# A change to a kernel

A Trainium2 kernel in raw Bass. Each change is traced through the code before it is run; then its result is given, and at the end why.

## The inputs

From the reference program:

~~~python
D_MODEL = 1024
BATCH = 1
SEQ = 256
DEPTH = 1
CHUNK = 64
CONV_W = D_MODEL // 2
CONV_K = 3
N_HEADS = 8
HEAD_DIM = 64
ATT_W = N_HEADS * HEAD_DIM
IDX_HEADS = 4
IDX_DIM = 64
IDX_TOPK = 256
IDX_SCALE = (IDX_HEADS * IDX_DIM) ** -0.5
SPLIT_SIZES = (CONV_W, CONV_W, CONV_W,
               ATT_W, ATT_W, ATT_W,
               IDX_HEADS * IDX_DIM, IDX_DIM, IDX_HEADS,
               D_MODEL, D_MODEL)
IN_W = sum(SPLIT_SIZES)
N_EXPERTS = 32
TOP_K = 4
D_FF = D_MODEL
SWIGLU_LIMIT = 7.0
SWIGLU_ALPHA = 1.702
EXPERT_BLOCK = 256
EPS = 1e-6
kernel_name = 'hybrid_conv_dsa_moe_adaln_block'
_drawn_inputs = setup_inputs
def setup_inputs(seed: int = 0) -> dict:
    key = jax.random.key(seed)
    ks = jax.random.split(key, 20)
    f32 = jnp.float32
    def dense(k, shape, fan_in):
        return jax.random.normal(k, shape, f32) * fan_in ** -0.5
    def gain(k, shape):
        return 1.0 + 0.1 * jax.random.normal(k, shape, f32)
    def bias(k, shape, s):
        return s * jax.random.normal(k, shape, f32)
    L = DEPTH
    return {
        'x': jax.random.normal(ks[0], (BATCH, SEQ, D_MODEL), f32),
        'c': jax.random.normal(ks[1], (BATCH, D_MODEL), f32),
        'w_ada': dense(ks[2], (L, D_MODEL, 6 * D_MODEL), D_MODEL),
        'b_ada': bias(ks[3], (L, 6 * D_MODEL), 0.02),
        'norm1_g': gain(ks[4], (L, D_MODEL)),
        'w_in': dense(ks[5], (L, D_MODEL, IN_W), D_MODEL),
        'conv_w': dense(ks[6], (L, CONV_K, CONV_W), CONV_K),
        'q_norm_g': gain(ks[7], (L, HEAD_DIM)),
        'k_norm_g': gain(ks[8], (L, HEAD_DIM)),
        'w_conv_out': dense(ks[9], (L, CONV_W, D_MODEL), CONV_W),
        'w_attn_out': dense(ks[10], (L, ATT_W, D_MODEL), ATT_W),
        'w_o': dense(ks[11], (L, D_MODEL, D_MODEL), D_MODEL),
        'norm2_g': gain(ks[12], (L, D_MODEL)),
        'w_router': dense(ks[13], (L, D_MODEL, N_EXPERTS), D_MODEL),
        'b_router': bias(ks[14], (L, N_EXPERTS), 0.01),
        'w_gate_up': dense(ks[15], (L, N_EXPERTS, D_MODEL, 2 * D_FF), D_MODEL),
        'b_gate_up': bias(ks[16], (L, N_EXPERTS, 2 * D_FF), 0.02),
        'w_down': dense(ks[17], (L, N_EXPERTS, D_FF, D_MODEL), D_FF),
        'b_down': bias(ks[18], (L, N_EXPERTS, D_MODEL), 0.02),
    }
def setup_inputs(seed=0):
    import zlib
    import numpy as np
    out = dict(_drawn_inputs(seed))
    spreads = {}
    factors = {'q_norm_g': 3.949, 'k_norm_g': 4.021, 'b_router': 3.2, 'b_gate_up': 8.0, 'b_down': 8.0}
    for name, (base, spread) in spreads.items():
        noise = np.random.default_rng([zlib.crc32(name.encode()), seed]).standard_normal(out[name].shape)
        drawn = base * np.exp(spread * noise) if base else spread * noise
        out[name] = __import__('jax').numpy.asarray(drawn.astype(out[name].dtype))
    for name, factor in factors.items():
        out[name] = (out[name] * factor).astype(out[name].dtype)
    return out
~~~

## The kernel

This version passes the check below. Parts that the changes do not touch are left out, as marked.

~~~python
from contextlib import ExitStack
import concourse.bass as bass
from concourse import mybir
F32 = mybir.dt.float32
BF16 = mybir.dt.bfloat16
I32 = mybir.dt.int32
U32 = mybir.dt.uint32
ALU = mybir.AluOpType
ACT = mybir.ActivationFunctionType
AX_X = mybir.AxisListType.X
P = 128
D = 1024
T = 256
NT = T // P
KC = D // P
CONV = 512
HEADS = 8
HD = 64
# ... lines 19 to 22 left out
EXPERTS = 32
ROUTE = 4
# ... lines 25 to 28 left out
EPS = 1e-6
# ... lines 30 to 32 left out
BANK = 512
# ... lines 34 to 48 left out
JOBS = (["qi", "kiwi", "q0", "q1", "k0", "k1", "v0", "v1", "xin0", "xin1", "gc0", "gc1", "mod4", "mod5", "gb0", "gb1",
         "mod6", "mod7", "ga0", "ga1", "ga2", "ga3", "mod8", "mod9", "gB0", "gB1", "gB2", "gB3", "mod10", "mod11"]
        + [f"pa{n}" for n in range(4)] + [f"pb{n}" for n in range(4)] + [f"wo{n}" for n in range(4)])
JOB = {name: i for i, name in enumerate(JOBS)}
UNITS = 2 * 4
FIRST_UNIT_JOB = JOB["xin0"]
def hybrid_block(nc, x, c, w_ada, b_ada, norm1_g, w_in, conv_w, q_norm_g, k_norm_g, w_conv_out, w_attn_out, w_o,
                 norm2_g, w_router, b_router, w_gate_up, b_gate_up, w_down, b_down, out):
    with ExitStack() as ctx:
        def sb(name, shape, dt=F32):
            return ctx.enter_context(nc.sbuf_tensor(name, shape, dt))
        def sem(name):
            return ctx.enter_context(nc.semaphore(name))
        ps = ctx.enter_context(nc.psum_tensor("ps", [P, 8, BANK], F32))
        ring = sb("ring", [P, RING, SLOT])
        xs = sb("xs", [P, NT, D])
        modacc = sb("modacc", [P, 2, D])
        featT = sb("featT", [P, 2048])
        work = sb("work", [P, 4096])
        g1_row = sb("g1_row", [P, D])
        a2_row = sb("a2_row", [P, D])
        sh2_row = sb("sh2_row", [P, D])
        g2_row = sb("g2_row", [P, D])
        prod = sb("prod", [P, BANK])
        iota = sb("iota", [P, T])
        ident = sb("ident", [P, P])
# ... lines 75 to 80 stand in the diff
        br = sb("br", [1, EXPERTS])
        vec = sb("vec", [P, 64])
        rank = sb("rank", [P, NT, EXPERTS])
        gate = sb("gate", [P, NT, EXPERTS])
        counts = sb("counts", [1, EXPERTS], I32)
# ... lines 86 to 91 left out
        v_tok = ov[:, 6144:7168].rearrange("p (i n) -> p i n", i=NT)
        yA = ov[:, 4096:5120].rearrange("p (c t) -> p c t", t=T)
        qT = ov[:, 7168:8192].rearrange("p (c t) -> p c t", t=T)
        kT = ov[:, 8192:9216].rearrange("p (c t) -> p c t", t=T)
        qiT = ov[:, 9216:9728].rearrange("p (c t) -> p c t", t=T)
        kiT = ov[:, 9728:9984]
        gains = ov[:, 9984:10112].rearrange("p (a d) -> p a d", a=2)
# ... lines 99 to 107 stand in the diff
        am = work[:, 1536:2048].rearrange("p (i s) -> p i s", i=NT)
        sq = work[:, 2048:2560]
        lg = work[:, 2048:3072].rearrange("p (b h s) -> p b h s", b=2, h=2)
        pT = work[:, 3072:4096].rearrange("p (b h s t) -> p b h s t", b=2, h=2, s=2)
        h2 = work[:, 0:2048].rearrange("p (i n) -> p i n", i=NT)
        bd = work[0:EXPERTS, 2048:3072]
        bias3 = work[0:96, 3072:4096].bitcast(BF16)
        bias_raw = modacc[0:96, :, :].rearrange("p i n -> p (i n)")
        part = [modacc[:, 0, :].bitcast(BF16).rearrange("p (i n) -> p i n", i=NT),
                modacc[:, 1, :].bitcast(BF16).rearrange("p (i n) -> p i n", i=NT),
                g1_row[:, :].bitcast(BF16).rearrange("p (i n) -> p i n", i=NT)]
        gT = prod[0:EXPERTS, 0:T]
# ... lines 120 to 133 left out
        silu_c = vec[:, 0:8]
# ... lines 135 to 138 left out
        ms = vec[:, 40:42]
        rstd = vec[:, 42:44]
# ... lines 141 to 143 left out
        hs = sb("hs", [P, 32])
        rt = sb("rt", [P, 64])
# ... lines 146 to 154 stand in the diff
        x_in = sem("x_in")
# ... lines 156 to 163 stand in the diff
        consts = sem("consts")
        dve_step = sem("dve_step")
# ... lines 166 to 175 left out
        mod_summed = sem("mod_summed")
# ... lines 177 to 179 left out
        job_done = sem("job_done")
# ... lines 181 to 201 left out
        x1_ready = sem("x1_ready")
        sumsq2 = sem("sumsq2")
        ms2_done = sem("ms2_done")
        std2_done = sem("std2_done")
        h2_ready = sem("h2_ready")
        h2_T = sem("h2_T")
        h2T_dve = sem("h2T_dve")
        h2T_act = sem("h2T_act")
        part0 = sem("part0")
        rest0 = sem("rest0")
        part1 = sem("part1")
        parts_ready = sem("parts_ready")
        router_done = sem("router_done")
        top_ready = sem("top_ready")
        top_exp = sem("top_exp")
        mask_b_ready = sem("mask_b_ready")
        gates_ready = sem("gates_ready")
        rank_done = sem("rank_done")
        gate_T = sem("gate_T")
        gT_ready = sem("gT_ready")
# ... lines 222 to 238 left out
        main_sems = (onehot_ready, sg_ready, gathered, xg_ready, gu_done, glu_ready, lin_ready, prod_ready,
# ... lines 240 to 247 left out
        GLU, LIN, AUX, YB = 4, 5, 6, 7
        MORE_PASSES = range(1, T // SLOTS)
        def slot(item):
            return ring[:, ITEM[item] % FRONT_RING, :]
# ... lines 252 to 254 left out
        def turns(eng, body):
            body(0, 0)
            with eng.Fori(0, (EXPERTS - 2) // 3) as group:
                for j in range(3):
                    body(1 + j, group)
            body(EXPERTS - 1, 0)
# ... lines 261 to 266 stand in the diff
                    if was[0] == "ada":
                        sp.wait_ge(ada_steps, KC * (was[1] + 1))
                    else:
                        sp.wait_ge(w_used, PE_ITEMS.index(was) + 1)
# ... lines 271 to 286 left out
            def load_expert(first, group):
# ... lines 288 to 306 left out
                if first == 0:
                    sp.wait_ge(merged, 4)
            turns(sp, load_expert)
            for i in range(NT):
                sp.wait_ge(fin_ready, i + 1)
                sp.dma_start(out[0, i * P:(i + 1) * P, :], xs[:, i, :]).then_inc(out_done, 16)
            sp.wait_ge(out_done, 16 * NT)
        @block.gpsimd
        def _(pool):
            pool.memset(ident[:], 0.0).then_inc(consts, 1)
# ... lines 317 to 325 stand in the diff
                               pattern=[[1, P]], channel_multiplier=-1).then_inc(consts, 1)
# ... lines 327 to 339 stand in the diff
            pool.wait_ge(gu_bias_in, 48)
            pool.wait_ge(pv_done, UNITS)
            n = 0
            for r in range(3):
                rs = slice(32 * r, 32 * r + 32)
                for step in range(r + 1):
                    if step:
                        pool.tensor_tensor(bias_raw[rs, :], bias_raw[rs, :], bias3[rs, :], ALU.subtract)\
                            .then_inc(bias_steps, 1)
                        n += 1
                        pool.wait_ge(bias_steps, n)
# ... lines 351 to 356 stand in the diff
            def step(ins):
# ... lines 358 to 372 stand in the diff
            for i in range(NT):
                act.activation(featT[:, 0:D], xs[:, i, :], ACT.Square, accum_out=ms[:, i:i + 1]).then_inc(sumsq1, 1)
                act.wait_ge(sumsq1, i + 1)
            act.wait_ge(ms1_done, 1)
            act.activation(rstd[:, :], ms[:, :], ACT.Sqrt).then_inc(std1_done, 1)
            act.wait_ge(xT_done, 1)
            act.wait_ge(mod1_ready, 1)
# ... lines 380 to 385 stand in the diff
                act.activation(dst, ps[:, 4 + j % 2, :], func, scale=scale).then_inc(bank_read[j % 2], 1)
            def fold(ap):
                return ap.rearrange("p c t -> p (c t)")
            job_copy("qi", fold(qiT))
            j = JOB["kiwi"]
            act.wait_ge(job_done, j + 1)
            step(act.activation(kiT, ps[:, 5, 0:T], ACT.Copy))
            act.activation(vec[:, 32:40], ps[:, 5, T:T + 8], ACT.Copy, scale=IDX_SCALE).then_inc(bank_read[1], 1)
# ... lines 394 to 400 left out
                                   ACT.Relu).then_inc(relu_done, 1)
            for i in range(NT):
# ... lines 403 to 412 stand in the diff
                               ACT.Copy).then_inc(qkT_ready, 1)
            def softmax_exp(u):
                i, w = u // 4, P * (u // 4 + 1)
                act.wait_ge(max_ready, u + 1)
                for h in range(2):
                    act.activation(lg[:, u % 2, h, 0:w], lg[:, u % 2, h, 0:w], ACT.Exp, bias=neg_max[:, u % 2, h:h + 1],
                                   accum_out=row_sum[:, u % 2, h:h + 1]).then_inc(exp_done, 1)
# ... lines 420 to 432 left out
            for name in JOBS[FIRST_UNIT_JOB:JOB["pa0"]]:
# ... lines 434 to 451 left out
                    probs_T_copy(k // 2)
                if k % 2 == 0 and k // 2 < UNITS:
# ... lines 454 to 474 stand in the diff
                               bias=rt[:, 24 + i:25 + i], accum_out=rt[:, 26 + i:27 + i]).then_inc(top_exp, 1)
            def evacuate_gather(sems, dst, v):
                act.wait_ge(sems[2], v)
                act.activation(dst, ps[:, AUX, :], ACT.Copy).then_inc(sems[3], 1)
# ... lines 479 to 488 left out
            def expert(first, group):
# ... lines 490 to 500 left out
                if first < EXPERTS - 1:
                    evacuate_gather(main_sems, xg, e + 2)
                evacuate_transposes(main_sems, sgT, e + 1)
# ... lines 504 to 506 left out
        def _(dve):
            n_step = [0]
            def step(ins):
                n_step[0] += 1
# ... lines 511 to 524 stand in the diff
            dve.tensor_copy(small[:, 0:28], ps[:, 7, 0:28]).then_inc(rows_out, 1)
            dve.wait_ge(sig_c_done, 1)
            dve.wait_ge(rows_out, 1)
            dve.tensor_tensor(silu_c, small[:, 0:8], sig_c, ALU.mult).then_inc(silu_done, 1)
            dve.wait_ge(silu_done, 1)
            dve.wait_ge(sumsq1, 2)
            dve.tensor_scalar(ms[:, :], ms[:, :], 1.0 / D, EPS, ALU.mult, ALU.add).then_inc(ms1_done, 1)
# ... lines 532 to 546 left out
            for i in range(NT):
# ... lines 548 to 551 left out
                for h in range(1, IDX_HEADS):
                    ins = dve.scalar_tensor_tensor(out=s, in0=relu[:, h % 2, h // 2, 0:w], scalar=wi[:, i, h:h + 1],
# ... lines 554 to 613 left out
            for name in JOBS[FIRST_UNIT_JOB:JOB["pa0"]]:
                j = JOB[name]
                n = int(name[-1])
                bank = ps[:, 4 + j % 2, :]
# ... lines 618 to 649 left out
            for n in range(4):
# ... lines 651 to 654 left out
                dve.wait_ge(job_done, j + 1)
                dve.wait_ge(bank_read[jg % 2], jg // 2 + 1)
                dve.tensor_tensor(s, ps[:, 4 + j % 2, :], s, ALU.mult).then_inc(bank_read[j % 2], 1)
# ... lines 658 to 664 stand in the diff
                dve.wait_ge(job_done, j + 1)
                if n:
                    dve.wait_ge(x1_ready, n)
# ... lines 668 to 725 stand in the diff
                ins.then_inc(sems[0], 1)
            def build_scatter(sems, e, lo):
                for i in range(NT):
                    ins = dve.tensor_scalar(sg[:, i], iota[:, lo].unsqueeze(1).broadcast_to([P, 2, SLOTS]),
                                            rank[:, i, bass.ds(e, 1)], gate[:, i, bass.ds(e, 1)], ALU.is_equal, ALU.mult)
                ins.then_inc(sems[1], 1)
            def pick_expert(e):
                dve.tensor_copy(pick_e[0:96, :], pick[:, bass.ds(e, 1)].broadcast_to([96, SLOTS])).then_inc(pick_ready, 1)
            def swiglu(sems, v):
# ... lines 735 to 743 left out
                dve.tensor_tensor(act_v, lin, sig, ALU.mult).then_inc(sems[9], 1)
            def evacuate_y(sems, bank, dst, v):
                dve.wait_ge(sems[13], v)
# ... lines 747 to 755 stand in the diff
                e = dve.snap(first + 3 * group)
                count = dve.value_load(counts[0:1, bass.ds(e, 1)])
# ... lines 758 to 761 left out
                with dve.If(count > SLOTS):
                    with dve.Fori(1, T // SLOTS) as p:
                        with dve.If(count > p * SLOTS):
# ... lines 765 to 770 left out
                            evacuate_y(more_sems, AUX, y_o, v)
                            dve.reg_add(more, more, 1)
                buffers_free()
                if first < EXPERTS - 1:
                    build_onehot(main_sems, e + 1, first_places)
                build_scatter(main_sems, e, first_places)
# ... lines 777 to 782 stand in the diff
            for i in range(NT):
                for half in range(2):
                    cols = slice(half * BANK, (half + 1) * BANK)
                    step(dve.tensor_tensor(prod[:], ps[:, 2 * i + half, :], g2_row[:, cols], ALU.mult))
                    ins = dve.tensor_tensor(xs[:, i, cols], xs[:, i, cols], prod[:], ALU.add)
# ... lines 788 to 792 left out
        def _(pe):
# ... lines 794 to 796 left out
            def feature_job(name, cols, item, src=hT, kc=KC, m=BANK):
# ... lines 798 to 801 left out
                for n, at in enumerate(cols):
                    for k in range(kc):
                        ins = pe.matmul(ps[:, 4 + j % 2, n * T:(n + 1) * T], w[:, k, at:at + P], src[:, k, :],
                                        start=(k == 0), stop=(k == kc - 1))
# ... lines 806 to 813 stand in the diff
                for i in range(NT):
                    ins = pe.transpose(ps[:, k // 2, (k % 2) * T + i * P:(k % 2) * T + (i + 1) * P],
                                       xn[:, i, k * P:(k + 1) * P], ident[:])
            ins.then_inc(xT_done, 1)
            pe.wait_ge(rows_out, 1)
# ... lines 819 to 826 stand in the diff
            used = [0]
            block_last = {"kiwi": ("in", "idx"), "q1": ("in", "q"), "k1": ("in", "k"), "v1": ("in", "v"),
# ... lines 829 to 837 left out
            def job(name):
                j = JOB[name]
                bank = ps[:, 4 + j % 2, :]
# ... lines 841 to 843 left out
                elif name == "kiwi":
# ... lines 845 to 850 left out
                    for i in range(NT):
                        for k in range(KC):
                            ins = pe.matmul(bank[:, T + 4 * i:T + 4 * i + 4], hT[:, k, i * P:(i + 1) * P],
                                            w[:, k, WI - QI:WI - QI + 4], start=(k == 0), stop=(k == KC - 1),
                                            skip_group_check=True)
# ... lines 856 to 868 left out
                    finish(feature_job(name, (2 * m * P, (2 * m + 1) * P), item=("in", f"{name[:-1]}{n // 2}")))
                elif name[:3] == "mod":
# ... lines 871 to 878 stand in the diff
                        pe.nop().then_inc(mod_summed, 1)
                elif name[:2] in ("pa", "pb"):
                    if name == "pa0":
                        pe.wait_ge(bank_read[0], JOB["gb0"] // 2 + 1)
                        pe.wait_ge(bank_read[1], JOB["gb1"] // 2 + 1)
# ... lines 884 to 887 left out
                else:
                    i, half = n // 2, n % 2
# ... lines 890 to 904 left out
            for i in range(NT):
                w = P * (i + 1)
                for h in range(IDX_HEADS):
                    half = slice(64 * (h % 2), 64 * (h % 2) + 64)
# ... lines 909 to 919 left out
            def logits(u):
# ... lines 921 to 926 left out
                for h in range(2):
                    half = slice(64 * h, 64 * h + 64)
# ... lines 929 to 941 left out
            def values(u):
# ... lines 943 to 946 left out
                if u == 0:
                    pe.wait_ge(bank_read[1], JOB["v1"] // 2 + 1)
                for h in range(2):
                    for s in range(n):
                        head = 2 * hp + h
                        ins = pe.matmul(ps[64 * h:64 * h + 64, 7, (u % 2) * P:(u % 2) * P + P],
# ... lines 953 to 959 stand in the diff
                    values(k // 2 - 1)
                if k % 2 == 1 and k // 2 < UNITS:
# ... lines 962 to 1001 stand in the diff
                    n = 0
                    for h in part:
                        for i in range(NT):
                            ins = pe.matmul(ps[:, AUX, k * SLOTS:(k + 1) * SLOTS], h[:, i, k * P:(k + 1) * P],
                                            onehot[:, i, :], start=(n == 0), stop=(n == 5))
                            n += 1
                ins.then_inc(sems[2], 1)
            def wait_sixth(first, group, q):
# ... lines 1010 to 1012 left out
            def gate_up(sems, src, first, group, main):
                for j in range(2):
                    for bank, at in ((GLU, 0), (LIN, FF)):
                        pe.matmul(ps[64 * j:64 * j + 64, bank, :], pick_e[0:96, :],
                                  bias3[:, at + j * BANK:at + (j + 1) * BANK], start=True, stop=False,
                                  skip_group_check=True)
# ... lines 1019 to 1049 left out
            def scatter(sems, src, rows_t, v, last=False):
                pe.wait_ge(sems[14], v)
                pe.wait_ge(sems[12], v)
                for i in range(NT):
                    for j in range(2):
# ... lines 1055 to 1065 stand in the diff
                e = pe.snap(first + 3 * group)
                count = pe.value_load(counts[0:1, bass.ds(e, 1)])
                def operands_ready():
# ... lines 1069 to 1072 left out
                with pe.If(count > SLOTS):
                    with pe.Fori(1, T // SLOTS) as p:
                        with pe.If(count > p * SLOTS):
# ... lines 1076 to 1079 left out
                            gate_up(more_sems, xg_o, first, group, False)
                            turn_act(more_sems, v)
                            down(more_sems, AUX, first, group, False, v)
# ... lines 1083 to 1085 left out
                gate_up(main_sems, xg, first, group, True)
                if first < EXPERTS - 1:
# ... lines 1088 to 1095 stand in the diff
            turns(pe, expert)
            scatter(main_sems, y, sgT, EXPERTS, last=True).then_inc(acc_done, 1)
_INS = ['x', 'c', 'w_ada', 'b_ada', 'norm1_g', 'w_in', 'conv_w', 'q_norm_g', 'k_norm_g', 'w_conv_out', 'w_attn_out',
        'w_o', 'norm2_g', 'w_router', 'b_router', 'w_gate_up', 'b_gate_up', 'w_down', 'b_down']
# ... lines 1100 to 1114 left out
~~~

## The check

Each version is built for the chip and then run in the instruction-level simulator with its race detector on. The run must end, and the outputs must be finite and agree with the reference within bounds. A version can fail by a data race, a semaphore race, a deadlock, NaN or inf, wrong values, a read of memory that it has not written, or a refusal by the build. The simulator fills memory that was never written with NaN and refuses most reads of bytes that still belong to an earlier tile.

## Change 1, to the kernel above

~~~diff
--- before.py
+++ after.py
@@ -75,6 +75,7 @@
         ones = sb("ones", [P, P])
         before = sb("before", [P, P], BF16)
         ones_b = sb("ones_b", [P, P], BF16)
+        zeros_b = sb("zeros_b", [1, P], BF16)
         pick = sb("pick", [96, EXPERTS])
         small = sb("small", [P, 32])
         wr = sb("wr", [P, KC, EXPERTS])
@@ -99,9 +100,10 @@
         xinS = ov[:, 10112:11136].rearrange("p (c t) -> p c t", t=T)
         conv_u = ov[:, 11136:12168].rearrange("p (c t) -> p c t", t=T + 2)
         rows = prod[0:28, 0:P]
+        ada_bias = prod[32:44, :]
         hT = featT[:, :].rearrange("p (c t) -> p c t", t=T)
         mT = hT
-        h2T = hT
+        h2T = featT[:, :].rearrange("p (i k t) -> p i k t", i=NT, k=KC)
         relu = work[:, 0:1024].rearrange("p (b h t) -> p b h t", b=2, h=2)
         yB = work[:, 0:1024].rearrange("p (c t) -> p c t", t=T)
         score = work[:, 1024:1536].rearrange("p (i s) -> p i s", i=NT)
@@ -146,9 +148,9 @@
         lr = sb("lr", [P, NT, EXPERTS])
         idx8 = sb("idx8", [P, NT, 8], U32)
         m_b = sb("m_b", [P, NT, EXPERTS], BF16)
-        hit = work[:, 0:256].rearrange("p (i k e) -> p i k e", i=NT, k=ROUTE)
-        hit_g = work[:, 256:512].rearrange("p (i k e) -> p i k e", i=NT, k=ROUTE)
-        mask = work[:, 512:576].rearrange("p (i e) -> p i e", i=NT)
+        hit = prod[:, 0:256].rearrange("p (i k e) -> p i k e", i=NT, k=ROUTE)
+        hit_g = prod[:, 0:256].rearrange("p (i k e) -> p i k e", i=NT, k=ROUTE)
+        mask = prod[:, 256:320].rearrange("p (i e) -> p i e", i=NT)
         landed = [sem(f"landed{s}") for s in range(RING)]
         w_used = sem("w_used")
         ada_steps = sem("ada_steps")
@@ -156,8 +158,6 @@
         rows_in = sem("rows_in")
         small_in = sem("small_in")
         gains_in = sem("gains_in")
-        ada_bias_in = [sem(f"ada_bias_in{i}") for i in range(2)]
-        modacc_zero = sem("modacc_zero")
         down_bias_in = sem("down_bias_in")
         gu_bias_in = sem("gu_bias_in")
         bias_steps = sem("bias_steps")
@@ -261,6 +261,11 @@
         block = ctx.enter_context(nc.Block())
         @block.sync
         def _(sp):
+            sp.dma_start(rows[0:8, :], c.rearrange("b (k p) -> (b k) p", p=P)).then_inc(rows_in, 16)
+            sp.dma_start(rows[8:16, :], norm1_g.rearrange("b (k p) -> (b k) p", p=P)).then_inc(rows_in, 16)
+            sp.dma_start(rows[16:28, :], conv_w.rearrange("b j (k p) -> (b j k) p", p=P)).then_inc(rows_in, 16)
+            sp.dma_start(ada_bias, b_ada.rearrange("b (k n) -> (b k) n", n=BANK)).then_inc(rows_in, 16)
+            sp.dma_start(xs[:], x[0].rearrange("(i p) n -> p i n", p=P)).then_inc(x_in, 16)
             for i, (kind, n) in enumerate(STREAM):
                 if i >= FRONT_RING:
                     was = STREAM[i - FRONT_RING]
@@ -317,9 +322,10 @@
             pool.memset(ones[:], 1.0).then_inc(consts, 1)
             pool.memset(ones_b[:], 1.0).then_inc(consts, 1)
             pool.memset(pick[:], 0.0).then_inc(consts, 1)
+            pool.memset(zeros_b[:], 0.0).then_inc(consts, 1)
             pool.iota(iota[:], [[1, T]], base=0, channel_multiplier=0,
                       allow_small_or_imprecise_dtypes=True).then_inc(consts, 1)
-            pool.wait_ge(consts, 5)
+            pool.wait_ge(consts, 6)
             pool.affine_select(out=ident[:], in_=ident[:], compare_op=ALU.not_equal, fill=1.0, base=0,
                                pattern=[[-1, P]], channel_multiplier=1).then_inc(consts, 1)
             pool.affine_select(out=before[:], in_=ones_b[:], compare_op=ALU.is_gt, fill=0.0, base=0,
@@ -327,13 +333,7 @@
             for r in range(3):
                 pool.affine_select(out=pick[:], in_=pick[:], compare_op=ALU.not_equal, fill=1.0, base=-32 * r,
                                    pattern=[[-1, EXPERTS]], channel_multiplier=1).then_inc(consts, 1)
-                pool.wait_ge(consts, 8 + r)
-            for p in range(6):
-                if p >= 2:
-                    pool.wait_ge(mod_summed, p - 1)
-                pool.memset(modacc[:, p % 2, :], 0.0).then_inc(modacc_zero, 1)
-                pool.wait_ge(modacc_zero, p + 1)
-                pool.dma_start(modacc[0:1, p % 2, :], b_ada[0:1, p * D:(p + 1) * D]).then_inc(ada_bias_in[p % 2], 16)
+                pool.wait_ge(consts, 9 + r)
             pool.wait_ge(mod_summed, 6)
             for r in range(3):
                 pool.dma_start(bias_raw[32 * r:32 * r + 32, :], b_gate_up[0]).then_inc(gu_bias_in, 16)
@@ -351,6 +351,15 @@
                     pool.tensor_copy(bias3[rs, :], bias_raw[rs, :]).then_inc(bias_steps, 1)
                     n += 1
                     pool.wait_ge(bias_steps, n)
+            for i in range(NT):
+                pool.wait_ge(part0, i + 1)
+                pool.wait_ge(h2_T, i + 1)
+                pool.tensor_tensor(h2[:, i, :], h2[:, i, :], part[0][:, i, :], ALU.subtract).then_inc(rest0, 1)
+                pool.wait_ge(rest0, i + 1)
+                pool.wait_ge(part1, i + 1)
+                pool.wait_ge(x1_ready, 4)
+                pool.tensor_tensor(part[2][:, i, :], h2[:, i, :], part[1][:, i, :], ALU.subtract)\
+                    .then_inc(parts_ready, 1)
         @block.scalar
         def _(act):
             n_step = [0]
@@ -358,15 +367,6 @@
                 n_step[0] += 1
                 ins.then_inc(act_step, 1)
                 act.wait_ge(act_step, n_step[0])
-            act.dma_start(xs[:], x[0].rearrange("(i p) n -> p i n", p=P)).then_inc(x_in, 16)
-            act.dma_start(rows[0:8, :], c.rearrange("b (k p) -> (b k) p", p=P)).then_inc(rows_in, 16)
-            act.dma_start(rows[8:16, :], norm1_g.rearrange("b (k p) -> (b k) p", p=P)).then_inc(rows_in, 16)
-            act.dma_start(rows[16:28, :], conv_w.rearrange("b j (k p) -> (b j k) p", p=P)).then_inc(rows_in, 16)
-            act.dma_start(wr[:], w_router[0].rearrange("(k p) e -> p k e", p=P)).then_inc(small_in, 16)
-            act.dma_start(br[:], b_router[0:1, :]).then_inc(small_in, 16)
-            act.dma_start(a2_row[:], norm2_g[0:1, :].broadcast_to([P, D])).then_inc(small_in, 16)
-            act.dma_start(gains[:, 0, :], q_norm_g[0:1, :].broadcast_to([P, HD])).then_inc(gains_in, 16)
-            act.dma_start(gains[:, 1, :], k_norm_g[0:1, :].broadcast_to([P, HD])).then_inc(gains_in, 16)
             act.wait_ge(rows_out, 1)
             act.activation(sig_c, small[:, 0:8], ACT.Sigmoid).then_inc(sig_c_done, 1)
             act.wait_ge(x_in, 16)
@@ -380,6 +380,11 @@
             for k in range(4, KC):
                 act.activation(hT[:, k, :], ps[:, k // 2, (k % 2) * T:(k % 2 + 1) * T], ACT.Identity, bias=sh1[:, k:k + 1],
                                scale=a1[:, k:k + 1]).then_inc(hT_act, 1)
+            act.dma_start(wr[:], w_router[0].rearrange("(k p) e -> p k e", p=P)).then_inc(small_in, 16)
+            act.dma_start(br[:], b_router[0:1, :]).then_inc(small_in, 16)
+            act.dma_start(a2_row[:], norm2_g[0:1, :].broadcast_to([P, D])).then_inc(small_in, 16)
+            act.dma_start(gains[:, 0, :], q_norm_g[0:1, :].broadcast_to([P, HD])).then_inc(gains_in, 16)
+            act.dma_start(gains[:, 1, :], k_norm_g[0:1, :].broadcast_to([P, HD])).then_inc(gains_in, 16)
             def job_copy(name, dst, func=ACT.Copy, scale=1.0):
                 j = JOB[name]
                 act.wait_ge(job_done, j + 1)
@@ -403,10 +408,10 @@
                 job_copy(f"q{i}", q_tok[:, i, :])
             for i in range(NT):
                 job_copy(f"k{i}", k_tok[:, i, :])
-            for i in range(NT):
-                job_copy(f"v{i}", v_tok[:, i, :])
             act.wait_ge(head_ms, 1)
             act.activation(hs[:], hs[:], ACT.Sqrt).then_inc(head_std, 1)
+            for i in range(NT):
+                job_copy(f"v{i}", v_tok[:, i, :])
             for n, dst in enumerate((qT, qT, kT, kT)):
                 act.wait_ge(qk_T, n + 1)
                 act.activation(dst[:, :, (n % 2) * P:(n % 2) * P + P], ps[:, n, :].rearrange("p (c t) -> p c t", c=4),
@@ -454,21 +459,32 @@
                     softmax_exp(k // 2)
             act.wait_ge(pv_done, UNITS)
             act.dma_start(bd, b_down[0]).then_inc(down_bias_in, 16)
-            for i in range(NT):
+            def square_sum(i):
                 act.wait_ge(x1_ready, 2 * i + 2)
-                act.activation(ps[:, 6:8, :], xs[:, i, :].rearrange("p (b n) -> p b n", b=2), ACT.Square,
-                               accum_out=ms[:, i:i + 1]).then_inc(sumsq2, 1)
-                act.wait_ge(sumsq2, i + 1)
-            act.wait_ge(ms2_done, 1)
-            act.activation(rstd[:, :], ms[:, :], ACT.Sqrt).then_inc(std2_done, 1)
-            act.wait_ge(h2_ready, 2)
-            act.wait_ge(bias_steps, 9)
-            act.activation(part[0], h2, ACT.Copy).then_inc(part0, 1)
-            act.wait_ge(h2_T, 1)
-            for b in range(2, 4):
-                act.activation(fold(h2T[:, 2 * b:2 * b + 2, :]), ps[:, b, :], ACT.Copy).then_inc(h2T_act, 1)
-            act.wait_ge(rest0, 1)
-            act.activation(part[1], h2, ACT.Copy).then_inc(part1, 1)
+                act.activation(h2[:, i, :], xs[:, i, :], ACT.Square, accum_out=ms[:, i:i + 1]).then_inc(sumsq2, 1)
+            def root(i):
+                act.wait_ge(ms2_done, i + 1)
+                act.activation(rstd[:, i:i + 1], ms[:, i:i + 1], ACT.Sqrt).then_inc(std2_done, 1)
+            def h2T_copy(i):
+                act.wait_ge(h2_T, i + 1)
+                act.wait_ge(job_done, len(JOBS))
+                act.activation(h2T[:, i, 4:8, :], ps[:, 2 * i + 1, :].rearrange("p (k t) -> p k t", k=4), ACT.Copy)\
+                   .then_inc(h2T_act, 1)
+            def split(i):
+                act.wait_ge(h2_ready, i + 1)
+                if i == 0:
+                    act.wait_ge(bias_steps, 9)
+                act.activation(part[0][:, i, :], h2[:, i, :], ACT.Copy).then_inc(part0, 1)
+                act.wait_ge(rest0, i + 1)
+                act.activation(part[1][:, i, :], h2[:, i, :], ACT.Copy).then_inc(part1, 1)
+            square_sum(0)
+            root(0)
+            split(0)
+            square_sum(1)
+            h2T_copy(0)
+            root(1)
+            h2T_copy(1)
+            split(1)
             for i in range(NT):
                 act.wait_ge(top_ready, i + 1)
                 act.activation(rt[:, 16 + 4 * i:20 + 4 * i], rt[:, 8 * i:8 * i + 4], ACT.Exp,
@@ -511,14 +527,19 @@
                 ins.then_inc(dve_step, 1)
                 dve.wait_ge(dve_step, n_step[0])
             def ada_pair(p):
-                dve.wait_ge(ada_bias_in[p % 2], 16 * (p // 2 + 1))
+                if p >= 2:
+                    dve.wait_ge(mod_summed, p - 1)
                 for b in (2 * p, 2 * p + 1):
                     wait_landed(dve, ("ada", b))
                     acc = modacc[:, p % 2, (b % 2) * BANK:(b % 2 + 1) * BANK]
                     for k in range(KC):
-                        dve.scalar_tensor_tensor(out=acc, in0=slot(("ada", b))[:, k * BANK:(k + 1) * BANK],
-                                                 scalar=silu_c[:, k:k + 1], in1=acc, op0=ALU.mult,
-                                                 op1=ALU.add).then_inc(ada_steps, 1)
+                        w = slot(("ada", b))[:, k * BANK:(k + 1) * BANK]
+                        if k == 0:
+                            ins = dve.tensor_scalar(acc, w, silu_c[:, 0:1], None, ALU.mult)
+                        else:
+                            ins = dve.scalar_tensor_tensor(out=acc, in0=w, scalar=silu_c[:, k:k + 1], in1=acc,
+                                                           op0=ALU.mult, op1=ALU.add)
+                        ins.then_inc(ada_steps, 1)
                         dve.wait_ge(ada_steps, KC * b + k + 1)
             dve.memset(conv_u[:, :, 0:2], 0.0)
             dve.wait_ge(rows_T, 1)
@@ -658,7 +679,7 @@
                 dve.wait_ge(bank_read[j % 2], j // 2 + 1)
                 dve.tensor_tensor(m, m, s, ALU.add).then_inc(merged, 1)
             dve.wait_ge(bank_read[1], JOB["mod5"] // 2 + 1)
-            for n in range(4):
+            def residual(n):
                 i, half = n // 2, n % 2
                 j = JOB[f"wo{n}"]
                 cols = slice(half * BANK, (half + 1) * BANK)
@@ -668,58 +689,50 @@
                 dve.tensor_tensor(prod[:], ps[:, 4 + j % 2, :], g1_row[:, cols], ALU.mult).then_inc(bank_read[j % 2], 1)
                 dve.wait_ge(bank_read[j % 2], j // 2 + 1)
                 dve.tensor_tensor(xs[:, i, cols], xs[:, i, cols], prod[:], ALU.add).then_inc(x1_ready, 1)
-            dve.wait_ge(sumsq2, 2)
-            dve.tensor_scalar(ms[:, :], ms[:, :], 1.0 / D, EPS, ALU.mult, ALU.add).then_inc(ms2_done, 1)
-            dve.wait_ge(std2_done, 1)
-            step(dve.reciprocal(rstd[:, :], rstd[:, :]))
-            for i in range(NT):
+            def norm2_ms(i):
+                dve.wait_ge(sumsq2, i + 1)
+                dve.tensor_scalar(ms[:, i:i + 1], ms[:, i:i + 1], 1.0 / D, EPS, ALU.mult, ALU.add).then_inc(ms2_done, 1)
+            def norm2_rows(i):
+                dve.wait_ge(std2_done, i + 1)
+                step(dve.reciprocal(rstd[:, i:i + 1], rstd[:, i:i + 1]))
                 step(dve.scalar_tensor_tensor(out=h2[:, i, :], in0=xs[:, i, :], scalar=rstd[:, i:i + 1], in1=a2_row[:],
                                               op0=ALU.mult, op1=ALU.mult))
                 dve.tensor_tensor(h2[:, i, :], h2[:, i, :], sh2_row[:], ALU.add).then_inc(h2_ready, 1)
-            dve.wait_ge(h2_T, 1)
-            for b in range(2):
-                dve.tensor_copy(h2T[:, 2 * b:2 * b + 2, :].rearrange("p c t -> p (c t)"), ps[:, b, :])\
+            def h2T_copy(i):
+                dve.wait_ge(h2_T, i + 1)
+                dve.wait_ge(job_done, len(JOBS))
+                dve.tensor_copy(h2T[:, i, 0:4, :], ps[:, 2 * i, :].rearrange("p (k t) -> p k t", k=4))\
                    .then_inc(h2T_dve, 1)
-            dve.wait_ge(part0, 1)
-            dve.wait_ge(h2_ready, 2)
-            dve.tensor_tensor(h2, h2, part[0], ALU.subtract).then_inc(rest0, 1)
-            dve.wait_ge(rest0, 1)
-            dve.wait_ge(part1, 1)
-            dve.tensor_tensor(part[2], h2, part[1], ALU.subtract).then_inc(parts_ready, 1)
-            dve.wait_ge(parts_ready, 1)
-            dve.wait_ge(consts, 10)
-            dve.wait_ge(router_done, 1)
-            step(dve.tensor_copy(lr[:], ps[:, AUX, 0:NT * EXPERTS].rearrange("p (i e) -> p i e", i=NT)))
-            for i in range(NT):
+            idxf = rt[:, 28:36].rearrange("p (i k) -> p i k", i=NT)
+            def route(i):
+                dve.wait_ge(router_done, i + 1)
+                step(dve.tensor_copy(lr[:, i, :], ps[:, AUX + i, 0:EXPERTS]))
                 step(dve.max(rt[:, 8 * i:8 * i + 8], lr[:, i, :]))
                 dve.tensor_scalar(rt[:, 24 + i:25 + i], rt[:, 8 * i:8 * i + 1], -1.0, None, ALU.mult)\
                    .then_inc(top_ready, 1)
                 step(dve.max_index(idx8[:, i, :], rt[:, 8 * i:8 * i + 8], lr[:, i, :]))
-            step(dve.tensor_copy(rt[:, 28:36].rearrange("p (i k) -> p i k", i=NT), idx8[:, :, 0:ROUTE]))
-            idxf = rt[:, 28:36].rearrange("p (i k) -> p i k", i=NT)
-            for i in range(NT):
+                step(dve.tensor_copy(idxf[:, i, :], idx8[:, i, 0:ROUTE]))
                 step(dve.tensor_tensor(hit[:, i], iota[:, 0:EXPERTS].unsqueeze(1).broadcast_to([P, ROUTE, EXPERTS]),
                                        idxf[:, i, :].unsqueeze(2).broadcast_to([P, ROUTE, EXPERTS]), ALU.is_equal))
                 step(dve.tensor_reduce(mask[:, i, :], hit[:, i].rearrange("p k e -> p e k"), AX_X, ALU.add))
-            dve.tensor_copy(m_b[:], mask).then_inc(mask_b_ready, 1)
-            dve.wait_ge(top_exp, 2)
-            step(dve.reciprocal(rt[:, 26:28], rt[:, 26:28]))
-            for i in range(NT):
-                step(dve.tensor_scalar(rt[:, 16 + 4 * i:20 + 4 * i], rt[:, 16 + 4 * i:20 + 4 * i], rt[:, 26 + i:27 + i],
-                                       None, ALU.mult))
-                step(dve.tensor_tensor(hit_g[:, i], hit[:, i],
-                                       rt[:, 16 + 4 * i:20 + 4 * i].unsqueeze(2).broadcast_to([P, ROUTE, EXPERTS]),
-                                       ALU.mult))
-                dve.tensor_reduce(gate[:, i, :], hit_g[:, i].rearrange("p k e -> p e k"), AX_X, ALU.add)\
-                   .then_inc(gates_ready, 1)
+                dve.tensor_copy(m_b[:, i, :], mask[:, i, :]).then_inc(mask_b_ready, 1)
+            dve.wait_ge(consts, 11)
+            residual(0)
+            residual(1)
+            norm2_ms(0)
+            norm2_rows(0)
+            residual(2)
+            residual(3)
+            h2T_copy(0)
+            norm2_ms(1)
+            norm2_rows(1)
+            route(0)
+            h2T_copy(1)
+            route(1)
             dve.wait_ge(rank_done, 1)
-            step(dve.scalar_tensor_tensor(out=rank[:], in0=ps[:, YB, 0:NT * EXPERTS].rearrange("p (i e) -> p i e", i=NT),
+            step(dve.scalar_tensor_tensor(out=rank[:], in0=ps[:, GLU, 0:NT * EXPERTS].rearrange("p (i e) -> p i e", i=NT),
                                           scalar=1.0, in1=mask, op0=ALU.add, op1=ALU.mult))
             step(dve.tensor_scalar(rank[:], rank[:], -1.0, None, ALU.add))
-            step(dve.tensor_copy(counts[:], ps[0:1, YB, NT * EXPERTS:(NT + 1) * EXPERTS]))
-            dve.wait_ge(gate_T, 1)
-            dve.tensor_copy(gT, ps[0:EXPERTS, AUX, 128:128 + T]).then_inc(gT_ready, 1)
-            dve.wait_ge(gates_ready, 2)
             def build_onehot(sems, e, lo):
                 for i in range(NT):
                     ins = dve.tensor_scalar(onehot[:, i, :], iota[:, lo], rank[:, i, bass.ds(e, 1)], None, ALU.is_equal)
@@ -747,9 +760,21 @@
                 dve.tensor_copy(dst, ps[:, bank, :]).then_inc(sems[14], 1)
             first_places = slice(0, SLOTS)
             build_onehot(main_sems, 0, first_places)
+            step(dve.tensor_copy(counts[:], ps[0:1, GLU, NT * EXPERTS:(NT + 1) * EXPERTS]))
             pick_expert(0)
             dve.wait_ge(pick_ready, 1)
             dve.nop().then_inc(routed, 1)
+            dve.wait_ge(top_exp, NT)
+            step(dve.reciprocal(rt[:, 26:28], rt[:, 26:28]))
+            for i in range(NT):
+                step(dve.tensor_scalar(rt[:, 16 + 4 * i:20 + 4 * i], rt[:, 16 + 4 * i:20 + 4 * i], rt[:, 26 + i:27 + i],
+                                       None, ALU.mult))
+                step(dve.tensor_tensor(hit_g[:, i], hit[:, i],
+                                       rt[:, 16 + 4 * i:20 + 4 * i].unsqueeze(2).broadcast_to([P, ROUTE, EXPERTS]),
+                                       ALU.mult))
+                dve.tensor_reduce(gate[:, i, :], hit_g[:, i].rearrange("p k e -> p e k"), AX_X, ALU.add)\
+                   .then_inc(gates_ready, 1)
+            dve.wait_ge(gates_ready, 2)
             more = dve.alloc_register("dve_more")
             dve.reg_mov(more, 0)
             def expert(first, group):
@@ -777,6 +802,9 @@
                 swiglu(main_sems, e + 1)
                 if first < EXPERTS - 1:
                     pick_expert(e + 1)
+                if not first:
+                    dve.wait_ge(gate_T, 1)
+                    dve.tensor_copy(gT, ps[0:EXPERTS, YB, 0:T]).then_inc(gT_ready, 1)
                 evacuate_y(main_sems, YB, y, e + 1)
             turns(dve, expert)
             dve.wait_ge(acc_done, 1)
@@ -806,8 +834,8 @@
                 return ins
             def finish(ins):
                 ins.then_inc(job_done, 1)
-            pe.wait_ge(consts, 6)
-            pe.wait_ge(rows_in, 48)
+            pe.wait_ge(consts, 7)
+            pe.wait_ge(rows_in, 64)
             pe.transpose(ps[:, 7, 0:28], rows, ident[0:28, 0:28]).then_inc(rows_T, 1)
             pe.wait_ge(xn_ready, 2)
             for k in range(KC):
@@ -819,8 +847,11 @@
             for p in range(2):
                 pe.wait_ge(ada_steps, 2 * KC * (p + 1))
                 for k in range(KC):
-                    ins = pe.matmul(ps[:, 7, 32 + 8 * p + k:33 + 8 * p + k], modacc[:, p, k * P:(k + 1) * P],
-                                    ones[:, 0:1], start=True, stop=True)
+                    o = ps[:, 7, 32 + 8 * p + k:33 + 8 * p + k]
+                    b = 2 * p + k // 4
+                    pe.matmul(o, modacc[:, p, k * P:(k + 1) * P], ones[:, 0:1], start=True, stop=False)
+                    ins = pe.matmul(o, ada_bias[:, (k % 4) * P:(k % 4 + 1) * P], ident[32:44, 32 + b:33 + b],
+                                    start=False, stop=True)
                 ins.then_inc(mod_summed, 1)
             pe.wait_ge(hT_dve, 4)
             pe.wait_ge(hT_act, 4)
@@ -871,8 +902,10 @@
                     b = int(name[3:])
                     wait_bank(j)
                     pe.wait_ge(ada_steps, KC * (b + 1))
-                    ins = pe.matmul(bank, ones[:], modacc[:, (b // 2) % 2, (b % 2) * BANK:(b % 2 + 1) * BANK],
-                                    start=True, stop=True)
+                    pe.matmul(bank, ones[:], modacc[:, (b // 2) % 2, (b % 2) * BANK:(b % 2 + 1) * BANK],
+                              start=True, stop=False)
+                    ins = pe.matmul(bank, ident[32:44, 32 + b:33 + b].broadcast_to([12, P]), ada_bias,
+                                    start=False, stop=True)
                     finish(ins)
                     if b % 2:
                         pe.wait_ge(job_done, j + 1)
@@ -953,7 +986,7 @@
                                         v_tok[:, s, head * HD:(head + 1) * HD], pT[:, u % 2, h, s, :],
                                         start=(s == 0), stop=(s == n - 1), skip_group_check=True)
                 ins.then_inc(pv_done, 1)
-            for name in JOBS[FIRST_UNIT_JOB:]:
+            for name in JOBS[FIRST_UNIT_JOB:JOB["wo3"]]:
                 job(name)
                 k = JOB[name] - FIRST_UNIT_JOB
                 if k >= 2 and k % 2 == 0 and k // 2 - 1 < UNITS:
@@ -962,40 +995,50 @@
                     probs_transpose(k // 2)
                 if k % 2 == 0 and k // 2 < UNITS:
                     logits(k // 2)
+            def turn_h2(i):
+                pe.wait_ge(h2_ready, i + 1)
+                for k in range(KC):
+                    ins = pe.transpose(ps[:, 2 * i + k // 4, (k % 4) * P:(k % 4 + 1) * P],
+                                       h2[:, i, k * P:(k + 1) * P], ident[:])
+                ins.then_inc(h2_T, 1)
+            def router(i):
+                pe.wait_ge(h2T_dve, i + 1)
+                pe.wait_ge(h2T_act, i + 1)
+                o = ps[:, AUX + i, 0:EXPERTS]
+                for k in range(KC):
+                    pe.matmul(o, h2T[:, i, k, :], wr[:, k, :], start=(k == 0), stop=False)
+                pe.matmul(o, ones[0:1, :], br[:], start=False, stop=True).then_inc(router_done, 1)
+            turn_h2(0)
+            job("wo3")
             pe.wait_ge(job_done, len(JOBS))
             pe.nop().then_inc(w_used, 2)
-            for i in range(NT):
-                pe.wait_ge(h2_ready, i + 1)
-                for k in range(KC):
-                    ins = pe.transpose(ps[:, k // 2, (k % 2) * T + i * P:(k % 2) * T + (i + 1) * P],
-                                       h2[:, i, k * P:(k + 1) * P], ident[:])
-            ins.then_inc(h2_T, 1)
-            pe.wait_ge(h2T_dve, 2)
-            pe.wait_ge(h2T_act, 2)
             pe.wait_ge(small_in, 48)
-            for i in range(NT):
-                o = ps[:, AUX, i * EXPERTS:(i + 1) * EXPERTS]
-                for k in range(KC):
-                    pe.matmul(o, h2T[:, k, i * P:(i + 1) * P], wr[:, k, :], start=(k == 0), stop=False)
-                ins = pe.matmul(o, ones[0:1, :], br[:], start=False, stop=True)
-            ins.then_inc(router_done, 1)
-            pe.wait_ge(consts, 10)
-            pe.wait_ge(mask_b_ready, 1)
-            pe.matmul(ps[:, YB, 0:32], before[:], m_b[:, 0, :], start=True, stop=True)
-            pe.matmul(ps[:, YB, 32:64], ones_b[:], m_b[:, 0, :], start=True, stop=False)
-            pe.matmul(ps[:, YB, 32:64], before[:], m_b[:, 1, :], start=False, stop=True)
-            pe.matmul(ps[:, YB, 64:96], ones_b[:], m_b[:, 0, :], start=True, stop=False)
-            pe.matmul(ps[:, YB, 64:96], ones_b[:], m_b[:, 1, :], start=False, stop=True).then_inc(rank_done, 1)
-            pe.wait_ge(gates_ready, 2)
-            for i in range(NT):
-                ins = pe.transpose(ps[0:EXPERTS, AUX, 128 + i * P:128 + (i + 1) * P], gate[:, i, :], ident[:])
-            ins.then_inc(gate_T, 1)
-            pe.wait_ge(gT_ready, 1)
-            pe.wait_ge(down_bias_in, 16)
+            router(0)
+            turn_h2(1)
+            router(1)
+            pe.wait_ge(consts, 11)
             for i in range(NT):
                 for half in range(2):
-                    pe.matmul(ps[:, 2 * i + half, :], gT[:, i * P:(i + 1) * P], bd[:, half * BANK:(half + 1) * BANK],
-                              start=True, stop=False, skip_group_check=True)
+                    pe.matmul(ps[:, 2 * i + half, :], zeros_b[:], ones_b[0:1, 0:1].broadcast_to([1, BANK]), start=True,
+                              stop=False, skip_group_check=True)
+            pe.wait_ge(mask_b_ready, 2)
+            pe.matmul(ps[:, GLU, 0:32], before[:], m_b[:, 0, :], start=True, stop=True)
+            pe.matmul(ps[:, GLU, 32:64], ones_b[:], m_b[:, 0, :], start=True, stop=False)
+            pe.matmul(ps[:, GLU, 32:64], before[:], m_b[:, 1, :], start=False, stop=True)
+            pe.matmul(ps[:, GLU, 64:96], ones_b[:], m_b[:, 0, :], start=True, stop=False)
+            pe.matmul(ps[:, GLU, 64:96], ones_b[:], m_b[:, 1, :], start=False, stop=True).then_inc(rank_done, 1)
+            def turn_gates():
+                pe.wait_ge(gates_ready, 2)
+                for i in range(NT):
+                    ins = pe.transpose(ps[0:EXPERTS, YB, i * P:(i + 1) * P], gate[:, i, :], ident[:])
+                ins.then_inc(gate_T, 1)
+            def down_biases():
+                pe.wait_ge(gT_ready, 1)
+                pe.wait_ge(down_bias_in, 16)
+                for i in range(NT):
+                    for half in range(2):
+                        pe.matmul(ps[:, 2 * i + half, :], gT[:, i * P:(i + 1) * P], bd[:, half * BANK:(half + 1) * BANK],
+                                  start=False, stop=False, skip_group_check=True)
             def gather(sems, v):
                 pe.wait_ge(sems[0], v)
                 for k in range(KC):
@@ -1055,11 +1098,10 @@
                         ins = pe.matmul(ps[:, 2 * i + j, :], rows_t[64 * j:64 * j + 64, i * P:(i + 1) * P],
                                         src[64 * j:64 * j + 64, :], start=False, stop=last, skip_group_check=True)
                 return ins
-            pe.wait_ge(parts_ready, 1)
-            pe.wait_ge(part1, 1)
+            pe.wait_ge(parts_ready, 2)
+            gather(main_sems, 1)
             pe.wait_ge(routed, 1)
             pe.wait_ge(bias_steps, 9)
-            gather(main_sems, 1)
             more = pe.alloc_register("pe_more")
             pe.reg_mov(more, 0)
             def expert(first, group):
@@ -1088,8 +1130,12 @@
                     gather(main_sems, e + 2)
                 if first:
                     scatter(main_sems, y, sgT, e)
+                else:
+                    turn_gates()
                 turn_act(main_sems, e + 1)
                 pe.nop().then_inc(w_used, 1)
+                if not first:
+                    down_biases()
                 down(main_sems, YB, first, group, True, e + 1)
                 pe.wait_ge(down_done, e + 1)
                 pe.nop().then_inc(w_used, 1)
~~~

### Trace

1. Hunks in order.
- `zeros_b`, [1,128] bf16, is new.
- `ada_bias = prod[32:44, :]`; h2T becomes (i,k,t) on featT.
- `hit`, `hit_g` and `mask` move from work to prod, with `hit_g` on `hit`'s bytes.
- `ada_bias_in` and `modacc_zero` go.
- Row and x loads move to SP; rows_in reaches 64.
- Pool gains a `zeros_b` memset, so consts rises by one; its modacc fills go, and it now makes rest0 and parts_ready.
- ACT's small loads move later, and the head Sqrt precedes the v copies.
- The second norm runs per row tile.
- ada_pair starts with a tensor_scalar. DVE's tail is reordered.
- PE adds bias matmuls (K=12), per-tile h2 transposes, the router in banks 6 and 7, ranks in bank 4, zero matmuls in banks 0–3, and gate transposes and down biases inside expert 0.

2. consts. The memsets of ident, ones, ones_b, pick and zeros_b plus the iota make 6, and Pool waits 6. ident's select gives 7, before's 8, pick's 9, 10 and 11, with `wait_ge(consts, 9 + r)` after each. PE waits 7 before its first ident read, and 11 before zeros_b and before. DVE waits 11 ahead of route. The counts match.

3. ada_bias. b_ada has 6144 values, so (k n) with n=512 gives 12 rows on partitions 32–43, beside rows on 0–27. Four DMAs raise rows_in to 64, and `pe.wait_ge(rows_in, 64)` needs all of them. `ident[32:44, 32 + b:33 + b]` holds 1 only on partition 32+b, so it selects row b. For p=1, k=5, b is 3 and the columns are 128–255: feature 3·512+128=1664=1024+5·128, correct. Both operands start at partition 32 and are fp32. Each pair opens with start=True and closes before the next pair, so another start clearing bank 7's bits harms no open sum. Does a visible write hit prod before mod11? The first printed one is residual(0), after all mod jobs; the left-out DVE lines cannot be judged.

4. modacc without fills. At k=0, `dve.tensor_scalar(acc, w, ...)` reads no acc, so every byte is written before it is read. Pair 2 reuses half 0 and waits mod_summed 1, set by the last matmul of p=0; pair 3 waits 2; pair 5 waits 4, set after the job of pair 3. Later k steps each wait ada_steps. This reuse is ordered.

5. Can the Sqrt before the v copies stall? head_ms is raised in left-out DVE lines. v0 and v1 are jobs 6 and 7, after k1 (5), and a norm of q and k heads has no visible need of v. No printed line makes it depend on the v copies.

6. Tail, first tile, for deadlock. PE issues wo0–wo2, then turn_h2(0) waits h2_ready 1. DVE does residuals 0 and 1 from wo0 and wo1, then norm2_ms(0) waits sumsq2 1. ACT's square_sum(0) waits x1_ready 2, which is met; root(0) follows ms2_done 1, and norm2_rows(0) follows std2_done 1 and raises h2_ready. PE transposes, then runs wo3. ACT split(0) needs bias_steps 9 (Pool, after pv_done) and rest0 1. Pool raises rest0 from part0 1 and h2_T 1, before its x1_ready 4 wait, so there is no circle. Residuals 2 and 3 use wo2 and wo3.

7. Second tile. ACT square_sum(1) waits x1_ready 4, then h2T_copy(0). DVE does h2T_copy(0), then norm2_ms(1) on sumsq2 2; root(1) follows ms2_done 2; norm2_rows(1) gives h2_ready 2. PE router(0) has both copies and turn_h2(1) follows. DVE route(0) waits router_done 1, already possible; h2T_copy(1), router(1) and route(1) follow. Split(1) needs rest0 2, whose Pool inputs are part0 2 and h2_T 2, and Pool's first trip, once it had raised rest0, further needed part1 1 and x1_ready 4. All proceed.

8. Bytes in that stretch. Square's junk goes to h2[:, i], and norm2_rows(i) writes it only after std2_done i+1, which follows sumsq2. Pool overwrites h2[:, i] only after part0 and h2_T, so ACT and PE have read it. part[2] lies on g1_row; x1_ready 4 follows the last multiply by g1_row. part[0] and part[1] lie on modacc, which Pool released at bias_steps 9. h2T lies on mT: both copies wait `job_done, len(JOBS)`, hence wo3 has finished reading. `idxf` uses rt 28–35, apart from 0–27.

9. PSUM. turn_h2 uses banks 0,1 then 2,3, after all eight units' values; DVE reads even banks and ACT odd ones. Zero matmuls into banks 0–3 come after router(1), which waited h2T_dve 2 and h2T_act 2. Router(1) in bank 7 comes after DVE's read of bank 6: it waits h2T_dve 2, which DVE raises only after route(0), whose copy of bank 6 is inside step(). Ranks in bank 4 wait mask_b_ready 2, after residual(2)'s read. Could gate_up overwrite bank 4 before counts is copied? The copy is inside step(), then `dve.nop().then_inc(routed, 1)`, and PE waits routed.

10. Accumulation. The Trainium skill's PSUM page says a first_mm matmul clears the bank's bits and sets those it writes. zeros_b with N=512 covers each bank, so the later start=False bias and scatter matmuls add onto zero. A More pass in expert 0 before down_biases adds in another order only. The moving operand's step 0 and K=1 on partition 0 fit a plain bf16 matmul.

11. prod as hit and gT. hit occupies 0–255 and mask 256–319. route(0) follows the sumsq2 2 wait, hence the last residual read. hit_g in place has the same access pattern, after the stepped mask reduction. gT (0–255) is written after gate_T, which follows gates_ready 2, the last hit read.

12. Expert 0. PE: gate_up, gather, turn_gates, turn_act, then gT_ready. DVE: gates finished before turns; after swiglu it waits gate_T, copies bank 7 and raises gT_ready; down writes YB only afterwards. No loop of waits. turn_act's bank is in left-out lines; it could meet the gT read only if it were YB, which nothing printed states.

13. DVE lost its parts_ready wait before build_onehot. hit is now outside work, which removes the visible reason for it. onehot's address is left out. PE's gather still waits parts_ready 2, and Pool waited part1 for each tile before raising it.

14. Forecast. No printed line gives a certain fault. The riskiest new access is Pool's in-place h2 subtraction beside ACT and PE readers, closed by `pool.wait_ge(h2_T, i + 1)` with the part0 wait. The remaining doubt is a race through left-out aliases (prod in the front, onehot, turn_act's bank). A pass is expected.

Verdict before the run: it passes the check (chance of passing: 77 in 100).

### Result

The version passed the check.

## Why change 1 passed

A near version deadlocked:

~~~text
DeadlockException: Deadlock detected!
simulate(): machine quiescent with 51 timeline(s) still parked — deadlock:
  core 0 I-1388: parked on SemWait { wait: SyncWait { sync_type: semaphore, id: 171, ant_name: Some("top_exp"), wait_mode: sem_ge_imm, wait_value: Some(4), wait_reg: None }, receive_overhead_ns: 7 }
  core 0 I-2879: parked on SemWait { wait: SyncWait { sync_type: semaphore, id: 178, ant_name: Some("onehot_ready"), wait_mode: sem_ge_imm, wait_value: Some(2), wait_reg: None }, receive_overhead_ns: 29 }
[cut]
~~~

From that version to this one:

~~~diff
--- before.py
+++ after.py
@@ -765,5 +765,5 @@
             dve.wait_ge(pick_ready, 1)
             dve.nop().then_inc(routed, 1)
-            dve.wait_ge(top_exp, 2 * NT)
+            dve.wait_ge(top_exp, NT)
             step(dve.reciprocal(rt[:, 26:28], rt[:, 26:28]))
             for i in range(NT):
~~~

The weak point is the moved gate block on DVE, which waits with `dve.wait_ge(top_exp, NT)`. ACT raises the semaphore only with `.then_inc(top_exp, 1)`, once per trip of `for i in range(NT):`. NT = 256/128 = 2, so its final value is 2, exactly what is asked.

Those two exponentials do not depend on anything behind the wait. They need `act.wait_ge(top_ready, i + 1)`, and `route(0)` and `route(1)` raise top_ready twice earlier in DVE's own order.

The near version asked for `2 * NT` = 4. Its message shows an instruction parked on top_exp with wait_value 4, which nothing can supply. DVE then never reaches its `expert` body, where `build_onehot(main_sems, e + 1, first_places)` would raise onehot_ready a second time. The second parked wait, onehot_ready at 2, is likely PE's `gather(main_sems, e + 2)` in expert 0, where `pe.wait_ge(sems[0], v)` has v = 2. The first increment came from the `build_onehot` ahead of the wait.

The rule comes from the code and the message: a wait must not exceed the increments that can come before it. A chip run of the near version is not run; the same counts would leave it hanging.

The trace in hindsight. The forecast was right. The trace missed the line on which the near version turns: step 12 says "gates finished before turns" and "No loop of waits" without counting top_exp, two increments against a wait of two. Steps 6 and 7 did the nearest work, following the per-tile waits to `route(1)`, but stopped before ACT's exponentials. Step 14 named Pool's in-place subtraction as the riskiest access; its closing lines hold, and the pass is consistent with them, though no run shown here removes them. Steps 3, 5, 12 and 13 leaned partly on left-out lines (front uses of prod, head_ms, turn_act's bank, onehot's address). The pass settles those doubts for the simulator on this input, not for the chip.

To carry over. When a block with its semaphore wait is moved or its producers are made per tile, count every increment that can happen before that wait and compare the total with the threshold. Then check that none of those producers needs something issued behind the wait.
